# A change to a kernel

A Trainium2 kernel in raw Bass. Each change is traced through the code before it is run; then its result is given, and at the end why.

## The inputs

From the reference program:

~~~python
D_MODEL = 1024
BATCH = 1
SEQ = 512
DEPTH = 2
ATT_WIDTH = D_MODEL // 2
ATT_DIM = 64
ATT_HEADS = ATT_WIDTH // ATT_DIM
ATT_KV_HEADS = 2
KV_WIDTH = ATT_KV_HEADS * ATT_DIM
ROPE_DIM = ATT_DIM // 4
ROPE_THETA = 500000.0
CMP_BLOCK = 32
CMP_STRIDE = 16
SEL_BLOCK = 64
SEL_TOPK = 16
WINDOW = 512
Q_BLOCK = 128
FORCE_BONUS = 1.0e4
M_WIDTH = D_MODEL - ATT_WIDTH
M_HEADS = 4
M_DIM = M_WIDTH // M_HEADS
M_CHUNK = 64
M_CONV = 4
D_FF = ((8 * D_MODEL // 3 + 127) // 128) * 128
FFN_CONV = 3
RMS_EPS = 1e-6
IN_SIZES = (ATT_WIDTH, KV_WIDTH, KV_WIDTH, KV_WIDTH, KV_WIDTH, KV_WIDTH, KV_WIDTH,
            3 * ATT_HEADS, 2 * M_WIDTH, M_WIDTH, 2 * M_HEADS, M_WIDTH)
IN_COLS = sum(IN_SIZES)
kernel_name = 'hybrid_nsa_mlstm_convffn_adaln'
_drawn_inputs = setup_inputs
def setup_inputs(seed: int = 0) -> dict:
    key = jax.random.key(seed)
    ks = jax.random.split(key, 24)
    n = jax.random.normal
    L_ = DEPTH
    x = n(ks[0], (BATCH, SEQ, D_MODEL), jnp.float32)
    c = n(ks[1], (BATCH, D_MODEL), jnp.float32)
    offset = jax.random.randint(ks[2], (BATCH, 1), 0, 4096, dtype=jnp.int32)
    positions = offset + jnp.arange(SEQ, dtype=jnp.int32)[None, :]
    f_bias = jnp.linspace(3.0, 6.0, M_HEADS, dtype=jnp.float32)[None, :] + 0.1 * n(ks[3], (L_, M_HEADS))
    i_bias = 0.1 * n(ks[4], (L_, M_HEADS))
    return {
        'x': x,
        'c': c,
        'positions': positions,
        'norm1_g': 1.0 + 0.05 * n(ks[5], (L_, D_MODEL)),
        'norm2_g': 1.0 + 0.05 * n(ks[6], (L_, D_MODEL)),
        'ada_w': n(ks[7], (L_, D_MODEL, 6 * D_MODEL)) * (0.5 * D_MODEL ** -0.5),
        'ada_b': 0.02 * n(ks[8], (L_, 6 * D_MODEL)),
        'w_in': n(ks[9], (L_, D_MODEL, IN_COLS)) * D_MODEL ** -0.5,
        'cmp_pos': 0.1 * n(ks[10], (L_, 2, CMP_BLOCK, ATT_DIM)),
        'cmp_w1': n(ks[11], (L_, 2, CMP_BLOCK * ATT_DIM, ATT_DIM)) * (CMP_BLOCK * ATT_DIM) ** -0.5,
        'cmp_w2': n(ks[12], (L_, 2, ATT_DIM, ATT_DIM)) * ATT_DIM ** -0.5,
        'att_norm_g': 1.0 + 0.05 * n(ks[13], (L_, ATT_WIDTH)),
        'm_conv_w': n(ks[14], (L_, M_CONV, 2 * M_WIDTH)) * M_CONV ** -0.5,
        'm_conv_b': 0.02 * n(ks[15], (L_, 2 * M_WIDTH)),
        'm_gate_b': jnp.concatenate([i_bias, f_bias], axis=-1),
        'm_norm_g': 1.0 + 0.05 * n(ks[16], (L_, M_WIDTH)),
        'w_out': n(ks[17], (L_, D_MODEL, D_MODEL)) * D_MODEL ** -0.5,
        'ffn_up': n(ks[18], (L_, D_MODEL, 2 * D_FF)) * D_MODEL ** -0.5,
        'ffn_conv_w': n(ks[19], (L_, FFN_CONV, D_FF)) * FFN_CONV ** -0.5,
        'ffn_conv_b': 0.02 * n(ks[20], (L_, D_FF)),
        'ffn_down': n(ks[21], (L_, D_FF, D_MODEL)) * D_FF ** -0.5,
        'final_g': 1.0 + 0.05 * n(ks[22], (D_MODEL,)),
    }
def setup_inputs(seed=0):
    import zlib
    import numpy as np
    out = dict(_drawn_inputs(seed))
    spreads = {}
    factors = {'norm2_g': 2.8, 'att_norm_g': 3.295, 'm_conv_b': 8.0, 'm_norm_g': 3.756, 'ffn_conv_b': 8.0}
    for name, (base, spread) in spreads.items():
        noise = np.random.default_rng([zlib.crc32(name.encode()), seed]).standard_normal(out[name].shape)
        drawn = base * np.exp(spread * noise) if base else spread * noise
        out[name] = __import__('jax').numpy.asarray(drawn.astype(out[name].dtype))
    for name, factor in factors.items():
        out[name] = (out[name] * factor).astype(out[name].dtype)
    return out
~~~

## The kernel

This version passes the check below. Parts that the changes do not touch are left out, as marked.

~~~python
from contextlib import ExitStack
import numpy as np
import concourse.bass as bass
from concourse import mybir
dt = mybir.dt
F32, F32R, BF16 = dt.float32, dt.float32r, dt.bfloat16
ALU = mybir.AluOpType
ACT = mybir.ActivationFunctionType
AX = mybir.AxisListType
P = 128
D = 1024
T = 512
L = 2
KD = D // P
TT = T // P
F = 2816
KF = F // P
NH, DH, NG = 8, 64, 2
R = NH // NG
MH, MD = 4, 128
MC, FC = 4, 3
HALF = 8
CB, CS = 32, 16
# ... lines 24 to 31 left out
PARS = [("ada_b", 48), ("norm1_g", KD), ("norm2_g", KD), ("m_conv_w", 4 * KD), ("cmp_pos", CB),
        ("ffn_conv_b", KF), ("m_conv_b", KD), ("ffn_conv_w", 3 * KF), ("att_norm_g", KD // 2),
        ("m_norm_g", KD // 2)]
AB, N1, N2, MW, CP, FB, MB, FW, MG = (sum(n for _, n in PARS[:i]) for i in range(9))
NPAR = sum(n for _, n in PARS)
U_QKV, U_MV, U_MO, U_MQK, U_OUT, U_UP, U_DOWN, UNITS = 0, 6, 8, 10, 14, 18, 40, 52
SLOT = 2048
RAW, HI = 3, 2
AUNITS = 24
ARING = 4
# ... lines 42 to 44 left out
LOW = 32
PB = 6
# ... lines 47 to 56 stand in the diff
AOUT = 20
# ... lines 58 to 62 left out
    before = [v for v in range(u) if slot_of(v) == slot_of(u)]
    return before[-1] + 1 if before else max(v for v in range(UNITS) if slot_of(v) == slot_of(u)) - UNITS + 1
def build(nc, x, c, positions, norm1_g, norm2_g, ada_w, ada_b, w_in, cmp_pos, cmp_w1, cmp_w2,
# ... lines 66 to 68 left out
    with ctx:
        cursor = [16512]
        def place(name, shape, dtype=F32, at=None):
            size = int(np.prod(shape[1:])) * (2 if dtype == BF16 else 4)
            if at is None:
                at = cursor[0]
                cursor[0] += (size + 31) // 32 * 32
            return nc.alloc_sbuf_tensor_at(name, shape, dtype, offset=at)
# ... lines 77 to 83 stand in the diff
        w_raw = place("w_raw", [P, RAW, SLOT])
# ... lines 85 to 91 left out
        craw = [sq[:], hm[:, 2, :], late_craw[:, 0, :], late_craw[:, 1, :]]
        ident = place("ident", [P, P])
        pick = place("pick", [P, MH], F32R)
        identb = place("identb", [P, P], BF16)
        tri = place("tri", [P, P], BF16)
        triT = place("triT", [P, P], BF16)
        ones = place("ones", [P, P])
# ... lines 99 to 103 left out
        par = place("par", [P, NPAR])
        cact = place("cact", [P, KD])
        mod = place("mod", [P, 48])
        am = place("am", [P, 2, KD])
# ... lines 108 to 113 stand in the diff
        union = cursor[0]
# ... lines 115 to 120 left out
            def place(self, name, shape, dtype=F32):
                size = (int(np.prod(shape[1:])) * 4 + 31) // 32 * 32
                t = place(name, shape, dtype, at=self.at)
                self.at += size
                assert self.at <= self.stop, (name, self.at - self.stop)
                return t
# ... lines 127 to 129 left out
        qk = place("qk", [P, NJ, T], F32R, at=tok_at)
        mw = place("mw", [P, 3, T], at=tok_at)
        mws = place("mws", [P, 2, W_ALL], at=tok_at + 3 * T * 4)
        v_sw = mix.place("v_sw", [P, TT, 2, NG, DH + 1])
        v_m = mix.place("v_m", [P, TT, MH, MD + 1])
        mixt_at = mix.at
        mixt = mix.place("mixt", [P, TT, D])
# ... lines 137 to 139 left out
        mqk = mix.place("mqk", [P, 2 * MH, T])
        xab = place("xab", [P, 4, 2, CS // 2 * NCP], at=mqk_at)
        w1 = place("w1", [P, 2, CB // 2, DH], at=mqk_at + 8192)
        arow = mix.place("arow", [P, T], F32R)
        late = mix.at
        pt = mix.place("pt", [P, 2, 2, T])
# ... lines 146 to 162 left out
        over = place("over", [P, TT, HALF], at=late + 4096 + 64 + 320)
# ... lines 164 to 171 stand in the diff
        hidv = att.place("hidv", [DH, NG, 4, NCP])
        kcmp = att.place("kcmp", [P, NG, NCP])
        vcmp = att.place("vcmp", [P, NG, R, DH])
# ... lines 175 to 182 stand in the diff
        ssq2 = att.place("ssq2", [P, TT, NH + MH])
        sqj = att.place("sqj", [P, MD])
# ... lines 185 to 187 left out
        psum = ctx.enter_context(nc.psum_tensor("psum", [P, 8, T], F32))
        bank = [psum[:, i, :] for i in range(8)]
        def sem(name):
            return ctx.enter_context(nc.semaphore(name))
# ... lines 192 to 199 left out
        s_const, s_ang, s_sin = sem("s_const"), sem("s_ang"), sem("s_sin")
        s_prT, s_pall, s_cact, s_xT = sem("s_prT"), sem("s_pall"), sem("s_cact"), sem("s_xT")
        s_hi, s_lo, s_used = sem("s_hi"), sem("s_lo"), sem("s_used")
# ... lines 203 to 211 left out
        s_cv1, s_cv2, s_cv3 = sem("s_cv1"), sem("s_cv2"), sem("s_cv3")
        s_craw = sem("s_craw")
        s_rope = sem("s_rope")
        s_ift, s_ib, s_ln, s_rows, s_col, s_acol = (sem(n) for n in
                                                    ("s_ift", "s_ib", "s_ln", "s_rows", "s_col", "s_acol"))
        s_tp, s_thi, s_tev = sem("s_tp"), sem("s_thi"), sem("s_tev")
        s_hid, s_hids, s_cmp, s_cmpev = sem("s_hid"), sem("s_hids"), sem("s_cmp"), sem("s_cmpev")
        s_cS, s_csub, s_cexp, s_cT, s_cTev, s_cO, s_cev = (sem(n) for n in (
            "s_cS", "s_csub", "s_cexp", "s_cT", "s_cTev", "s_cO", "s_cev"))
# ... lines 221 to 228 stand in the diff
        s_rt2, s_mixa, s_mixm = sem("s_rt2"), sem("s_mixa"), sem("s_mixm")
        s_mT, s_mhi, s_mlo = sem("s_mT"), sem("s_mhi"), sem("s_mlo")
        s_xu = sem("s_xu")
        s_y1, s_y2, s_z, s_fv, s_fhi, s_flo = (sem(n) for n in (
            "s_y1", "s_y2", "s_z", "s_fv", "s_fhi", "s_flo"))
        s_fin, s_yT, s_yev = sem("s_fin"), sem("s_yT"), sem("s_yev")
# ... lines 235 to 250 stand in the diff
            if t < TT - 1:
# ... lines 252 to 279 left out
        def _(sp):
# ... lines 281 to 310 left out
            def load_ada(j):
                sp.wait_ge(s_aused, EARLY)
                sp.dma_start(a_slot[j % ARING].rearrange("p (k n) -> p k n", k=KD // 2), ada_rows(0, j))\
                    .then_inc(s_a[j % ARING], 16)
# ... lines 315 to 323 stand in the diff
                    sp.wait_ge(s_aused, j - 5 + 1)
                sp.dma_start(a_out[i % 5].rearrange("p (k n) -> p k n", k=KD // 2), ada_rows(0, j))\
                    .then_inc(s_e[i], 16)
            def load_next(n):
                l, j = divmod(AOUT + n, AUNITS)
                for i in range(2):
                    if n == 0:
                        sp.wait_ge(s_mixm, MH)
# ... lines 332 to 374 left out
                def beside(step):
                    if l == 0 and step == 0:
                        load_next(0)
                    for n in range(1, NEXT):
                        if l == 0 and NEXT_LOAD[n] == step:
                            load_next(n)
# ... lines 381 to 393 left out
        def _(pool):
# ... lines 395 to 414 left out
            def low(l, u):
                pool.wait_ge(s_hi, l * UNITS + u + 1)
                g.tensor_tensor(w_lo[:, slot_of(u), :], w_raw[:, slot_of(u), :],
                                w_hi[:, u % HI, :].bitcast(F32), ALU.subtract).then_inc(s_lo, 1)
# ... lines 419 to 447 left out
            for l in range(L):
                pool.wait_ge(s_ss, 2 * l + 1)
                low_by_quarters(l, 1)
# ... lines 451 to 478 stand in the diff
# ... lines 479 to 504 left out
        def _(act):
# ... lines 506 to 532 left out
            def high(l, u, n=SLOT):
                r = slot_of(u)
                before = sum(slot_of(v) == r for v in range(u))
                per = sum(slot_of(v) == r for v in range(UNITS))
                act.wait_ge(s_w[r], l * (32 * per) + 32 * (before + 1))
                act.wait_ge(s_used, l * UNITS + u - 1 + CREDIT)
                s.activation(w_hi[:, u % HI, 0:n], w_raw[:, r, 0:n], ACT.Copy).then_inc(s_hi, 1)
# ... lines 540 to 566 left out
            for l in range(L):
# ... lines 568 to 584 left out
                for u in range(U_OUT):
# ... lines 586 to 592 left out
                    if u == U_MV + 1:
                        for t in range(TT):
# ... lines 595 to 605 stand in the diff
                        for t in range(TT):
                            projected(act, l, 0, t)
                            s.activation(tok[:, 0:NH, t, :].rearrange("p h (s d) -> p h s d", s=2),
                                         bank[t].rearrange("p (h s d) -> p h s d", h=NH, s=1)
                                         .broadcast_to([P, NH, 2, DH]), ACT.Copy).then_inc(s_qev, 1)
# ... lines 611 to 618 stand in the diff
                                s.activation(craw[c8 - MH], bank[c8 % 4], ACT.Copy).then_inc(s_craw, 1)
                    if u == U_MQK:
# ... lines 621 to 627 left out
                    if u == U_MQK + 1:
# ... lines 629 to 633 left out
                        s.activation(fe[:], fe[:], ACT.Ln, bias=ones[0:MH, 0:1]).then_inc(s_ln, 1)
                        for t in range(TT):
# ... lines 636 to 671 stand in the diff
                                 scale=par[:, MG + c8:MG + c8 + 1]).then_inc(s_mhi, 1)
                for h in range(MH + 1):
                    if h < MH:
                        for j in range(TT):
# ... lines 676 to 680 left out
# ... lines 681 to 687 stand in the diff
# ... lines 688 to 730 left out
        def _(dve):
# ... lines 732 to 762 left out
# ... lines 763 to 768 stand in the diff
                                axis=AX.X, op=ALU.add).then_inc(s_ms, 1)
# ... lines 770 to 772 left out
                v.tensor_tensor(diag[:], ident[:].unsqueeze(1).broadcast_to([P, TT, P]),
                                ms[:].unsqueeze(2).broadcast_to([P, TT, P]), ALU.mult).then_inc(s_dg, 1)
# ... lines 775 to 878 left out
            for l in range(L):
# ... lines 880 to 948 left out
                for n in range(4):
# ... lines 950 to 979 stand in the diff
                for r in range(R):
# ... lines 981 to 993 left out
                for t in range(TT):
# ... lines 995 to 1016 stand in the diff
# ... lines 1017 to 1021 left out
                gates = gat[:].rearrange("p t (h b) -> p t h b", b=3)
# ... lines 1023 to 1028 left out
                for t in range(TT):
                    dve.wait_ge(s_cO, l * TT + t + 1)
                    v.tensor_tensor(mixt[:, t, 0:T].rearrange("p (h d) -> p h d", h=NH),
# ... lines 1032 to 1069 stand in the diff
                                           scalar=par[:, MG + c8:MG + c8 + 1], in1=h_hi[:, c8, :].bitcast(F32),
                                           op0=ALU.mult, op1=ALU.subtract).then_inc(s_mlo, 1)
                def head_out(h):
                    for e in range(2):
                        dve.wait_ge(s_mO, l * 8 + 2 * h + e + 1)
                        ps = bank[6 + e][:, 0:2 * (MD + 1)].rearrange("p (t d) -> p t d", t=2)
# ... lines 1076 to 1089 left out
                for h in range(MH):
                    for j in range(TT):
# ... lines 1092 to 1094 left out
                            dve.wait_ge(s_mO, l * 8 + 2 * (h - 1))
# ... lines 1096 to 1106 stand in the diff
                        dve.wait_ge(s_rt2, l * 2 + 1)
                        v.reciprocal(ssq2[:, :, 0:NH], ssq2[:, :, 0:NH])
                        dve.drain()
                        for t in range(TT):
                            o3 = mixt[:, t, 0:T].rearrange("p (h d) -> p h d", h=NH)
# ... lines 1112 to 1169 left out
        def _(pe):
# ... lines 1171 to 1298 left out
            for l in range(L):
# ... lines 1300 to 1365 left out
                def compressed_outputs(t):
                    pe.wait_ge(s_cTev, l * 2 + (2 if t >= 2 else t // 2 + 1))
                    for g in range(NG):
                        last = m(bank[C_BANK[t]][:, g * R * DH:(g + 1) * R * DH], pT[:, t, g, :],
                                 vcmp[:, g].rearrange("p r d -> p (r d)"), start=True, stop=True)
# ... lines 1371 to 1409 stand in the diff
                    for n in ((0,), (), (1, 2), (3, 4))[kk]:
# ... lines 1411 to 1414 left out
                def beside_mqk(i, kk):
# ... lines 1416 to 1431 left out
                    else:
# ... lines 1433 to 1442 stand in the diff
                token_unit(l, U_MO + 1, 512, beside_mo2)
                for i in range(4):
# ... lines 1445 to 1448 left out
                    else:
# ... lines 1450 to 1524 stand in the diff
                    if z >= 3:
                        pe.wait_ge(s_mWS, l * 16 + z - 2)
                    ps, bc = pair(z % 3)
                    m(ps[:, 0:n], mqk[:, MH + h, j * P:(j + 1) * P], mqk[:, h, j * P:T], start=True, stop=True)
                    m(bc[:, 0:n], pick[:, h:h + 1].broadcast_to([P, P]), arow[:, j * P:T], start=True, stop=False)
                    m(bc[:, 0:P], identb[:], triT[:], start=False, stop=True).then_inc(s_mS, 1)
# ... lines 1531 to 1543 left out
# ... lines 1544 to 1552 stand in the diff
# ... lines 1553 to 1651 left out
~~~

## The check

Each version is built for the chip and then run in the instruction-level simulator with its race detector on. The run must end, and the outputs must be finite and agree with the reference within bounds. A version can fail by a data race, a semaphore race, a deadlock, NaN or inf, wrong values, a read of memory that it has not written, or a refusal by the build. The simulator fills memory that was never written with NaN and refuses most reads of bytes that still belong to an earlier tile.

## Change 1, to the kernel above

~~~diff
--- before.py
+++ after.py
@@ -47,10 +47,17 @@
 NJ = 16
 J_K, J_X = 8, 12
 T_BANK = (4, 5, 7, 6)
-NW = NH * TT
-BH = 2
-NB = NH // BH
-BW = BH * TT
+BLOCKS = [(t, g) for t in range(TT) for g in range(NG)]
+NBLK = len(BLOCKS)
+STEPS = [(b, kb) for b, (t, g) in enumerate(BLOCKS) for kb in range(t + 1)]
+NZ = len(STEPS)
+FIRST = [STEPS.index((b, 0)) for b in range(NBLK)]
+LAST = [STEPS.index((b, t)) for b, (t, g) in enumerate(BLOCKS)]
+MAXES = [(b, h) for b in range(NBLK) for h in range(R)]
+WHOLE = 16
+NE = WHOLE + 2 * (len(MAXES) - WHOLE)
+MAX_A = {0: 16, 1: 17, 2: 18, 3: 19, 4: 20, 5: 22, 6: 23, 7: 24, 8: 26, 9: 27, 10: 28, 11: 29, 12: 30, 13: 31}
+MAX_B = {4: 21, 7: 25}
 W_OFF = [0, 512, 896, 1152]
 W_ALL = 1280
 AIN = 12
@@ -77,7 +84,8 @@
         xT = place("xT", [P, KD, T])
         qm = place("qm", [P, NH, T], F32R, at=cursor[0])
         h_hi = place("h_hi", [P, KD, T], F32R)
-        ot = place("ot", [DH + 1, 2, T], at=cursor[0])
+        t12 = place("t12", [P, 2, 2, R, DH], at=cursor[0])
+        sqb = place("sqb", [P, R, DH], at=cursor[0] + 4 * 4 * T)
         late_craw = place("late_craw", [P, 2, T], at=cursor[0] + 2 * 4 * T)
         h_lo = place("h_lo", [P, KD, T], F32R)
         raw_at = cursor[0]
@@ -108,6 +116,8 @@
         cos = place("cos", [P, TT, 2, HALF])
         sin = place("sin", [P, TT, 2, HALF])
         cmask = place("cmask", [P, TT, NCP])
+        branch = place("branch", [P, 2])
+        own = place("own", [P, R])
         gate_b = place("gate_b", [MH, L, 2])
         ada_at = cursor[0]
         a_raw = place("a_raw", [P, 2, SLOT])
@@ -164,8 +174,6 @@
         att = Region(ada_at, union)
         ib, fb, fe, brow = (att.place(n, [MH, T]) for n in ("ib", "fb", "fe", "brow"))
         mrow = fe
-        t12 = place("t12", [P, 2, 2, TT, DH], at=ada_at)
-        sqb = place("sqb", [P, TT, DH], at=ada_at + 4096)
         gat = att.place("gat", [P, TT, NGATE])
         csc = place("csc", [P, TT, NH, NCP], at=hm_at)
         hidk = att.place("hidk", [DH, NG, NCP])
@@ -175,8 +183,8 @@
         w2 = att.place("w2", [DH, 2, DH])
         cmx = att.place("cmx", [P, TT, NH])
         csum = att.place("csum", [P, TT, NH])
-        nmx = att.place("nmx", [P, NB, TT, BH, 2])
-        coef = att.place("coef", [P, 2, TT])
+        nmx = att.place("nmx", [P, NBLK, 2 * R])
+        coef = att.place("coef", [P, 2, R])
         acol = att.place("acol", [P, 2, TT, MH])
         den = att.place("den", [P, 2, 2])
         ssq = att.place("ssq", [P, TT, NH + MH])
@@ -221,8 +229,7 @@
         s_gat = sem("s_gat")
         s_S, s_nm, s_ST, s_exp, s_PV = (sem(n) for n in ("s_S", "s_nm", "s_ST", "s_exp", "s_PV"))
         s_nr, s_nrow = sem("s_nr"), sem("s_nrow")
-        s_qm0, s_qm = sem("s_qm0"), sem("s_qm")
-        s_oev, s_oT = sem("s_oev"), sem("s_oT")
+        s_qm = sem("s_qm")
         s_gated, s_comb, s_asq = sem("s_gated"), sem("s_comb"), sem("s_asq")
         s_mS, s_mW, s_mWS = sem("s_mS"), sem("s_mW"), sem("s_mWS")
         s_mO, s_mev = sem("s_mO"), sem("s_mev")
@@ -235,16 +242,13 @@
         block = ctx.enter_context(nc.Block())
         def pair(i):
             return bank[2 * i], bank[2 * i + 1]
-        CONV_AT = {3: MH, 5: MH + 2}
+        CONV_AT = {2: (MH, 2), 4: (MH, 1), 6: (MH, 0), 7: (MH + 2, 2), 9: (MH + 2, 1), 10: (MH + 2, 0)}
         C_BANK = (6, 7, 4, 5)
-        def score_bank(w):
-            return 4 if w < BW and w % 2 else 6
-        BESIDE, AHEAD = (0, 2, 3, 5, 7, 8, 8, 8, 8), (1, 0, 1, 1, 1, 0, 0, 0)
-        def beside(z):
-            b, i = z // BW + 1, z % BW
-            return range(b * BW + BESIDE[i], b * BW + BESIDE[i + 1]) if b < NB else range(0)
-        def done_beside(z):
-            return BW + sum(len(beside(i)) for i in range(z + 1))
+        def max_events(m):
+            return (m,) if m < WHOLE else (2 * m - WHOLE, 2 * m - WHOLE + 1)
+        def block_q(tile, b):
+            t, gr = BLOCKS[b]
+            return tile[:, gr * R:(gr + 1) * R, t * P:(t + 1) * P]
         def unit_used(eng, l, u):
             eng.wait_ge(s_used, l * UNITS + (u + 1 + CREDIT))
         def projected(eng, l, group, t):
@@ -315,9 +319,9 @@
             def load_out(j):
                 i = j - AIN
                 if i < 2:
-                    sp.wait_ge(s_ST, NW)
+                    sp.wait_ge(s_ST, NZ)
                 elif i == 2:
-                    sp.wait_ge(s_asq, NH)
+                    sp.wait_ge(s_asq, NBLK)
                 elif i < 5:
                     sp.wait_ge(s_mS, MH * TT)
                 else:
@@ -451,28 +455,27 @@
                 g.memset(v_sw[:, :, :, :, DH:DH + 1], 1.0)
                 g.memset(v_m[:, :, :, MD:MD + 1], 1.0)
                 pool.drain().then_inc(s_vone, 1)
-                for u in range(2, 16):
-                    if u == U_OUT + 1:
-                        unit_used(pool, l, U_OUT - 1)
-                        for h in range(BH, NH):
-                            q = qk[:, h, :].bitcast(F32)
-                            g.tensor_tensor(qm[:, h, :], q, ones[:, 0:1].broadcast_to([P, T]), ALU.mult)\
-                                .then_inc(s_qm, 1)
+                for u in range(2, 15):
                     if u in (4, 5):
                         low_part(l, u, 4 * 288)
                     else:
                         low(l, u)
-                for h in range(NH):
-                    pool.wait_ge(s_gated, l * NH + h + 1)
-                    o3 = mixt[:, :, h * DH:(h + 1) * DH]
+                unit_used(pool, l, U_OUT - 1)
+                for b in range(2, NBLK):
+                    g.tensor_tensor(block_q(qm, b), block_q(qk, b).bitcast(F32),
+                                    ones[:, 0:1].unsqueeze(2).broadcast_to([P, R, P]), ALU.mult).then_inc(s_qm, 1)
+                for b, (t, gr) in enumerate(BLOCKS):
+                    pool.wait_ge(s_gated, l * NBLK + b + 1)
+                    o3 = mixt[:, t, gr * R * DH:(gr + 1) * R * DH].rearrange("p (h d) -> p h d", h=R)
                     for br in range(2):
-                        g.tensor_tensor(o3, o3, t12[:, h % 2, br], ALU.add)
+                        g.tensor_tensor(o3, o3, t12[:, b % 2, br], ALU.add)
                         if br == 0:
                             pool.drain()
                     pool.drain()
-                    if h >= 1:
-                        pool.wait_ge(s_asq, l * NH + h)
+                    if b >= 1:
+                        pool.wait_ge(s_asq, l * NBLK + b)
                     g.tensor_tensor(sqb[:], o3, o3, ALU.mult).then_inc(s_comb, 1)
+                low(l, 15)
                 for q in range(4):
                     for c8 in (2 * q, 2 * q + 1):
                         if c8 < KD - 2:
@@ -595,11 +598,6 @@
                             projected(act, l, 3, t)
                             s.activation(v_m[:, t, :, 0:MD], bank[t].rearrange("p (h d) -> p h d", h=MH), ACT.Copy)\
                                 .then_inc(s_mvev, 1)
-                    if u == U_MQK + 3:
-                        act.wait_ge(s_col, l + 1)
-                        cols = bank[6][:, 0:2 * TT * MH].rearrange("p (i t h) -> p i t h", i=2, t=TT)
-                        s.activation(acol[:, 0], cols[:, 0], ACT.Copy)
-                        s.activation(acol[:, 1], cols[:, 1], ACT.Exp, scale=-1.0).then_inc(s_acol, 1)
                     if u < U_OUT - 1:
                         high(l, u + 2, n=width(u + 2))
                     if u == 1:
@@ -611,8 +609,8 @@
                     if u >= U_MQK:
                         unit_used(act, l, u)
                         if u == U_OUT - 1:
-                            s.activation(qm[:, 0:BH, :], qk[:, 0:BH, :].bitcast(F32), ACT.Copy)\
-                                .then_inc(s_qm0, 1)
+                            for b in range(2):
+                                s.activation(block_q(qm, b), block_q(qk, b).bitcast(F32), ACT.Copy)
                         for c8 in (2 * (u - U_MQK), 2 * (u - U_MQK) + 1):
                             conv_first(c8)
                             if c8 >= MH:
@@ -636,36 +634,34 @@
                             act.wait_ge(s_csub, l * TT + t + 1)
                             s.activation(csc[:, t], csc[:, t], ACT.Exp).then_inc(s_cexp, 1)
                 def max_rows(b):
-                    act.wait_ge(s_nr, l * NB + b + 1)
-                    if b:
-                        act.wait_ge(s_qm, l * (NH - BH) + BH * b)
-                    else:
-                        act.wait_ge(s_qm0, l + 1)
-                    s.activation(qm[DH:DH + 2, BH * b:BH * (b + 1), :], psum[DH:DH + 2, 6:6 + BH, :], ACT.Copy)\
-                        .then_inc(s_nrow, 1)
+                    act.wait_ge(s_nr, l * NBLK + b + 1)
+                    if b >= 2:
+                        act.wait_ge(s_qm, l * (NBLK - 2) + b - 1)
+                    rows = bank[4 + b if b < 2 else 2 * (FIRST[b] % 2)][DH:DH + 2 * R, 0:P]
+                    for h in range(R):
+                        last = s.activation(block_q(qm, b)[DH:DH + 2 * R, h, :], rows, ACT.Copy,
+                                            scale=own[DH:DH + 2 * R, h:h + 1])
+                    last.then_inc(s_nrow, 1)
+                act.drain()
                 max_rows(0)
-                def evacuate(h):
-                    act.wait_ge(s_PV, l * NW + TT * h + TT)
-                    if h:
-                        act.wait_ge(s_oT, l * NH + h)
-                    s.activation(ot[:], psum[0:DH + 1, 4:6, :], ACT.Copy).then_inc(s_oev, 1)
-                for z in range(NW):
-                    if z % TT == 1 and z > TT:
-                        evacuate(z // TT - 1)
-                    if z % BW == BW - 1 and z < NW - 1:
-                        max_rows(z // BW + 1)
-                    if z == 2:
-                        high(l, U_OUT + 1)
-                    if z == 20:
+                max_rows(1)
+                for z, (b, kb) in enumerate(STEPS):
+                    if z == 13:
                         for c8 in range(2, 2 * MH):
                             conv_silu(c8)
-                    n = (TT - z % TT) * P
-                    act.wait_ge(s_ST, l * NW + z + 1)
+                    if z == 15:
+                        high(l, U_OUT + 1)
+                    act.wait_ge(s_ST, l * NZ + z + 1)
                     if z >= 2:
-                        act.wait_ge(s_PV, l * NW + z - 1)
-                    s.activation(pt[:, z % 2, :, 0:n], psum[:, 2 * (z % 2):2 * (z % 2) + 2, 0:n], ACT.Exp)\
-                        .then_inc(s_exp, 1)
-                evacuate(NH - 1)
+                        act.wait_ge(s_PV, l * NZ + z - 1)
+                    s.activation(pt[:, z % 2], psum[:, 2 * (z % 2):2 * (z % 2) + 2, :], ACT.Exp).then_inc(s_exp, 1)
+                    if z + 2 < NZ and STEPS[z + 2][1] == 0:
+                        max_rows(STEPS[z + 2][0])
+                act.wait_ge(s_col, l + 1)
+                cols = bank[6][:, 0:2 * TT * MH].rearrange("p (i t h) -> p i t h", i=2, t=TT)
+                s.activation(acol[:, 0], cols[:, 0], ACT.Copy)
+                s.activation(acol[:, 1], cols[:, 1], ACT.Exp, scale=-1.0).then_inc(s_acol, 1)
+                act.drain()
                 def mixer_high(c8):
                     act.wait_ge(s_mT, l * KD + c8 + 1)
                     s.activation(h_hi[:, c8, :], bank[c8 % 4], ACT.Copy,
@@ -681,7 +677,7 @@
                             s.activation(mw[:, z % 3, 0:n], pair(z % 3)[1][:, 0:n], ACT.Exp,
                                          bias=acol[:, 0, j, h:h + 1]).then_inc(s_mW, 1)
                     if h == 1:
-                        act.wait_ge(s_asq, l * NH + NH)
+                        act.wait_ge(s_asq, l * NBLK + NBLK)
                         s.activation(ssq2[:, :, 0:NH], ssq[:, :, 0:NH], ACT.Sqrt, bias=eps[:, 0:1],
                                      scale=1.0 / DH).then_inc(s_rt2, 1)
                     if h == MH:
@@ -763,6 +759,11 @@
             for i in range(4):
                 last = v.tensor_copy(par_all[:, i, 0:tile_rows[i]], bank[7][:, i * P:i * P + tile_rows[i]])
             last.then_inc(s_pall, 1)
+            dve.wait_ge(s_const, 1)
+            v.tensor_reduce(out=branch[:], in_=ident[:, DH:DH + 2 * R].rearrange("p (h b) -> p b h", b=2),
+                            axis=AX.X, op=ALU.add)
+            v.tensor_reduce(out=own[:], in_=ident[:, DH:DH + 2 * R].rearrange("p (h b) -> p h b", b=2),
+                            axis=AX.X, op=ALU.add)
             def rstd(n):
                 dve.wait_ge(s_ss, n + 1)
                 v.tensor_reduce(out=ms[:], in_=bank[7][:, 0:3 * TT].rearrange("p (s t) -> p t s", t=TT),
@@ -950,30 +951,32 @@
                     dve.wait_ge(s_thi, l * (NJ - 4) + n + 1)
                     v.tensor_tensor(qk[0:DH, J_X + n, :], bank[T_BANK[n]][0:DH, :], qk[0:DH, J_K + n, :].bitcast(F32),
                                     ALU.subtract)
-                    row = DH + n // NG
-                    v.tensor_copy(qk[DH:P, J_X + n, :], ident[DH:P, row:row + 1].broadcast_to([DH, T]))\
+                    br = n // NG
+                    v.tensor_copy(qk[DH:P, J_X + n, :], branch[DH:P, br:br + 1].broadcast_to([DH, T]))\
                         .then_inc(s_tev, 1)
                 for h in range(NH):
                     dve.wait_ge(s_thi, l * (NJ - 4) + 4 + h + 1)
                     low = qk[DH:P, h, :]
                     v.scalar_tensor_tensor(out=low, in0=bank[T_BANK[h % 4]][DH:P, :], scalar=DH ** -0.5,
                                            in1=low.bitcast(F32), op0=ALU.mult, op1=ALU.subtract).then_inc(s_tev, 1)
+                def conv_tap(c0, k):
+                    sh = MC - 1 - k
+                    for c8 in (c0, c0 + 1):
+                        if k == 2 and c0 >= MH:
+                            dve.wait_ge(s_craw, l * MH + c8 - MH + 1)
+                        elif k == 2:
+                            dve.wait_ge(s_cv1, l * 2 * MH + c8 + 1)
+                        last = v.scalar_tensor_tensor(
+                            out=mqk[:, c8, sh:T], in0=(bank[c8 % 4] if c0 < MH else craw[c8 - MH])[:, 0:T - sh],
+                            scalar=par[:, MW + k * KD + c8:MW + k * KD + c8 + 1], in1=mqk[:, c8, sh:T],
+                            op0=ALU.mult, op1=ALU.add)
+                        if k == 0:
+                            last.then_inc(s_cv2, 1)
+                    if k:
+                        dve.drain()
                 def conv_rest(c0):
                     for k in (2, 1, 0):
-                        sh = MC - 1 - k
-                        for c8 in (c0, c0 + 1):
-                            if k == 2 and c0 >= MH:
-                                dve.wait_ge(s_craw, l * MH + c8 - MH + 1)
-                            elif k == 2:
-                                dve.wait_ge(s_cv1, l * 2 * MH + c8 + 1)
-                            last = v.scalar_tensor_tensor(
-                                out=mqk[:, c8, sh:T], in0=(bank[c8 % 4] if c0 < MH else craw[c8 - MH])[:, 0:T - sh],
-                                scalar=par[:, MW + k * KD + c8:MW + k * KD + c8 + 1], in1=mqk[:, c8, sh:T],
-                                op0=ALU.mult, op1=ALU.add)
-                            if k == 0:
-                                last.then_inc(s_cv2, 1)
-                        if k:
-                            dve.drain()
+                        conv_tap(c0, k)
                 conv_rest(0)
                 dve.wait_ge(s_cmp, l + 1)
                 v.tensor_copy(kcmp[:].rearrange("p g n -> p (g n)"), bank[5][:, 0:NG * NCP])
@@ -995,22 +998,6 @@
                     v.tensor_tensor(csc[:, t], csc[:, t], cmx[:, t, :].unsqueeze(2).broadcast_to([P, NH, NCP]),
                                     ALU.subtract).then_inc(s_csub, 1)
                 conv_rest(2)
-                dve.wait_ge(s_ln, l + 1)
-                one = ones[0:MH, 0:1].broadcast_to([MH, T])
-                v.scalar_tensor_tensor(out=fb[:], in0=fb[:], scalar=0.0, in1=fe[:], op0=ALU.min, op1=ALU.subtract)
-                dve.drain()
-                v.tensor_tensor_scan(brow[:], one, fb[:], 0.0, ALU.mult, ALU.add)
-                dve.drain()
-                v.tensor_tensor(ib[:], ib[:], brow[:], ALU.subtract)
-                dve.drain()
-                v.tensor_tensor_scan(fb[:], one, ib[:], -3.0e38, ALU.mult, ALU.max)
-                dve.drain()
-                v.tensor_tensor(mrow[:], brow[:], fb[:], ALU.add)
-                v.tensor_scalar(arow[0:MH, :], fb[:], -1.0, None, ALU.mult)
-                dve.drain()
-                v.scalar_tensor_tensor(out=arow[LOW:LOW + MH, :], in0=fb[:], scalar=-1.0,
-                                       in1=arow[0:MH, :].bitcast(F32), op0=ALU.mult, op1=ALU.subtract)
-                dve.drain().then_inc(s_rows, 1)
                 dve.wait_ge(s_cexp, l * TT + TT)
                 v.tensor_reduce(out=csum[:], in_=csc[:], axis=AX.X, op=ALU.add)
                 dve.drain()
@@ -1032,38 +1019,69 @@
                                     bank[C_BANK[t]].rearrange("p (h d) -> p h d", h=NH),
                                     csum[:, t, :].unsqueeze(2).broadcast_to([P, NH, DH]), ALU.mult)\
                         .then_inc(s_cev, 1)
-                def maxima(w):
-                    h, t = w // TT, w % TT
-                    b, n = score_bank(w), (t + 1) * P
-                    dve.wait_ge(s_S, l * NW + w + 1)
-                    v.tensor_reduce(out=nmx[:, h // BH, t, h % BH, :], in_=psum[:, b:b + 2, 0:n],
-                                    axis=AX.X, op=ALU.max, negate=True).then_inc(s_nm, 1)
-                for w in range(BW):
-                    maxima(w)
-                def gated(h):
-                    dve.wait_ge(s_oT, l * NH + h + 1)
-                    ps = psum[:, 6:8, 0:TT * (DH + 1)].rearrange("p b (t d) -> p b t d", t=TT)
+                def gate_scan():
+                    dve.wait_ge(s_ln, l + 1)
+                    one = ones[0:MH, 0:1].broadcast_to([MH, T])
+                    v.scalar_tensor_tensor(out=fb[:], in0=fb[:], scalar=0.0, in1=fe[:], op0=ALU.min, op1=ALU.subtract)
+                    dve.drain()
+                    v.tensor_tensor_scan(brow[:], one, fb[:], 0.0, ALU.mult, ALU.add)
+                    dve.drain()
+                    v.tensor_tensor(ib[:], ib[:], brow[:], ALU.subtract)
+                    dve.drain()
+                    v.tensor_tensor_scan(fb[:], one, ib[:], -3.0e38, ALU.mult, ALU.max)
+                    dve.drain()
+                    v.tensor_tensor(mrow[:], brow[:], fb[:], ALU.add)
+                    v.tensor_scalar(arow[0:MH, :], fb[:], -1.0, None, ALU.mult)
+                    dve.drain()
+                    v.scalar_tensor_tensor(out=arow[LOW:LOW + MH, :], in0=fb[:], scalar=-1.0,
+                                           in1=arow[0:MH, :].bitcast(F32), op0=ALU.mult, op1=ALU.subtract)
+                    dve.drain().then_inc(s_rows, 1)
+                def maxima(m):
+                    b, h = MAXES[m]
+                    t, gr = BLOCKS[b]
+                    n = (t + 1) * P
+                    for i, e in enumerate(max_events(m)):
+                        dve.wait_ge(s_S, l * NE + e + 1)
+                        if m < WHOLE:
+                            out, src = nmx[:, b, 2 * h:2 * h + 2], bank[6 + e % 2][:, 0:2 * n]\
+                                .rearrange("p (b n) -> p b n", b=2)
+                        else:
+                            out, src = nmx[:, b, 2 * h + i:2 * h + i + 1], bank[6 + e % 2][:, 0:n]
+                        v.tensor_reduce(out=out, in_=src, axis=AX.X, op=ALU.max, negate=True).then_inc(s_nm, 1)
+                for m in range(WHOLE):
+                    maxima(m)
+                def gated(b):
+                    t, gr = BLOCKS[b]
+                    dve.wait_ge(s_PV, l * NZ + LAST[b] + 1)
+                    ps = psum[:, 4:6, 0:R * (DH + 1)].rearrange("p b (h d) -> p b h d", h=R)
                     v.reciprocal(coef[:], ps[:, :, :, DH])
                     dve.drain()
-                    v.tensor_tensor(coef[:], coef[:], gates[:, :, h, 1:3].rearrange("p t b -> p b t"), ALU.mult)
+                    v.tensor_tensor(coef[:], coef[:],
+                                    gates[:, t, gr * R:(gr + 1) * R, 1:3].rearrange("p h b -> p b h"), ALU.mult)
                     dve.drain()
-                    if h >= 2:
-                        dve.wait_ge(s_comb, l * NH + h - 1)
-                    v.tensor_tensor(t12[:, h % 2], ps[:, :, :, 0:DH],
-                                    coef[:].unsqueeze(3).broadcast_to([P, 2, TT, DH]), ALU.mult)\
+                    if b >= 2:
+                        dve.wait_ge(s_comb, l * NBLK + b - 1)
+                    v.tensor_tensor(t12[:, b % 2], ps[:, :, :, 0:DH],
+                                    coef[:].unsqueeze(3).broadcast_to([P, 2, R, DH]), ALU.mult)\
                         .then_inc(s_gated, 1)
-                def squares(h):
-                    dve.wait_ge(s_comb, l * NH + h + 1)
-                    v.tensor_reduce(out=ssq[:, :, h], in_=sqb[:], axis=AX.X, op=ALU.add).then_inc(s_asq, 1)
-                for z in range(NW):
-                    for w in beside(z):
-                        maxima(w)
+                def squares(b):
+                    t, gr = BLOCKS[b]
+                    dve.wait_ge(s_comb, l * NBLK + b + 1)
+                    v.tensor_reduce(out=ssq[:, t, gr * R:(gr + 1) * R], in_=sqb[:], axis=AX.X, op=ALU.add)\
+                        .then_inc(s_asq, 1)
+                for z, (b, kb) in enumerate(STEPS):
+                    if z in MAX_A:
+                        maxima(MAX_A[z])
+                    if z == LAST[b]:
+                        gated(b)
+                    if z in MAX_B:
+                        maxima(MAX_B[z])
                     if z in CONV_AT:
-                        conv_rest(CONV_AT[z])
-                    if z % TT == 0 and z:
-                        gated(z // TT - 1)
-                        if z > TT:
-                            squares(z // TT - 2)
+                        conv_tap(*CONV_AT[z])
+                    if z == 14:
+                        gate_scan()
+                    if z == LAST[b] and b >= 1:
+                        squares(b - 1)
                 def mixer_low(c8):
                     dve.wait_ge(s_mhi, l * KD + c8 + 1)
                     v.scalar_tensor_tensor(out=h_lo[:, c8, :], in0=bank[c8 % 4],
@@ -1096,11 +1114,8 @@
                         v.scalar_tensor_tensor(out=mws[:, h % 2, W_OFF[j]:W_OFF[j] + n],
                                                in0=pair(z % 3)[0][:, 0:n], scalar=MSCALE, in1=mw[:, z % 3, 0:n],
                                                op0=ALU.mult, op1=ALU.mult).then_inc(s_mWS, 1)
-                        if z == 1:
-                            gated(NH - 1)
                         if z == 3:
-                            squares(NH - 2)
-                            squares(NH - 1)
+                            squares(NBLK - 1)
                         if j == 1 and h >= 1:
                             head_out(h - 1)
                     if h == 1:
@@ -1371,39 +1386,35 @@
                     last.then_inc(s_cO, 1)
                 def gate_columns():
                     pe.wait_ge(s_rows, l + 1)
-                    pe.wait_ge(s_cev, l * TT + 1)
+                    pe.wait_ge(s_nm, l * NE + NE)
                     for i, rows in enumerate((ib, mrow)):
                         for t in range(TT):
                             last = m(bank[6][:, i * 16 + t * MH:i * 16 + (t + 1) * MH],
                                      rows[:, t * P:(t + 1) * P], ident[0:MH, 0:MH], start=True, stop=True)
                     last.then_inc(s_col, 1)
-                def scores(w, after_head=None):
-                    h, t = w // TT, w % TT
-                    b, n = score_bank(w), (t + 1) * P
-                    if w == 0:
-                        pe.wait_ge(s_cev, l * TT + TT)
-                        pe.wait_ge(s_acol, l + 1)
-                    elif after_head is not None:
-                        pe.wait_ge(s_gated, l * NH + after_head + 1)
-                    elif w >= BW:
-                        if w == BW:
-                            pe.wait_ge(s_nrow, l * NB + 1)
-                        pe.wait_ge(s_nm, l * NW + w)
-                    elif w >= 2:
-                        pe.wait_ge(s_nm, l * NW + w - 1)
-                    for br in range(2):
-                        ps = bank[b + br]
-                        m(ps[:, 0:n], qk[:, h, t * P:(t + 1) * P], qk[:, J_K + 2 * br + h // R, 0:n],
-                          start=True, stop=False)
-                        last = m(ps[:, t * P:n], identb[:], tri[:], start=False, stop=True)
-                    last.then_inc(s_S, 1)
+                def maxima(n):
+                    b, h = MAXES[n]
+                    t, gr = BLOCKS[b]
+                    keys, q = (t + 1) * P, qk[:, gr * R + h, t * P:(t + 1) * P]
+                    for i, e in enumerate(max_events(n)):
+                        if e < 2:
+                            pe.wait_ge(s_cev, l * TT + TT)
+                        else:
+                            pe.wait_ge(s_nm, l * NE + e - 1)
+                        if n < WHOLE:
+                            ps = bank[6 + e % 2][:, 0:2 * keys].rearrange("p (b n) -> p b n", b=2)
+                            m(ps, q, qk[:, J_K + gr:J_K + gr + 3:2, 0:keys], start=True, stop=False)
+                            last = m(ps[:, :, t * P:keys], identb[:], tri[:].unsqueeze(1).broadcast_to([P, 2, P]),
+                                     start=False, stop=True)
+                        else:
+                            ps = bank[6 + e % 2]
+                            m(ps[:, 0:keys], q, qk[:, J_K + 2 * i + gr, 0:keys], start=True, stop=False)
+                            last = m(ps[:, t * P:keys], identb[:], tri[:], start=False, stop=True)
+                        last.then_inc(s_S, 1)
                 def max_rows(b):
-                    pe.wait_ge(s_nm, l * NW + (b + 1) * BW)
-                    for h in range(BH):
-                        for t in range(TT):
-                            last = m(bank[6 + h][DH:DH + 2, t * P:(t + 1) * P], nmx[:, b, t, h, :], ident[:],
-                                     start=True, stop=True)
-                    last.then_inc(s_nr, 1)
+                    pe.wait_ge(s_nm, l * NE + max_events(R * b + R - 1)[-1] + 1)
+                    m(bank[4 + b if b < 2 else 2 * (FIRST[b] % 2)][DH:DH + 2 * R, 0:P], nmx[:, b, :], ident[:],
+                      start=True, stop=True).then_inc(s_nr, 1)
                 def beside_mo1(kk):
                     if kk == 0:
                         gate_rows()
@@ -1433,10 +1444,8 @@
                         if kk in (1, 2):
                             compressed_outputs(2 * (kk - 1))
                             compressed_outputs(2 * (kk - 1) + 1)
-                        if kk == 3:
-                            gate_columns()
-                        for w in ((), (), (), (), (0,), (1,), (2, 3), (4, 5))[kk]:
-                            scores(w)
+                        for n in range(3 * kk - 9, 3 * kk - 6) if kk >= 3 else ():
+                            maxima(n)
                 token_unit(l, U_MV, 512, beside_ada(U_MV))
                 token_unit(l, U_MV + 1, 512, beside_ada(U_MV + 1))
                 token_unit(l, U_MO, 512, beside_mo1)
@@ -1450,75 +1459,56 @@
                         pe.wait_ge(s_cv2, l * 2 * MH + 2 * i - 2)
                     column_unit(u, (bank[2 * i % 4], bank[(2 * i + 1) % 4]), KD, h_of, True, True,
                                 between=lambda kk: beside_mqk(i, kk))
-                for w in range(6, BW):
-                    scores(w)
+                maxima(WHOLE - 1)
                 max_rows(0)
+                max_rows(1)
                 def key_scores(z):
-                    h, kb = z // TT, z % TT
-                    n, g = (TT - kb) * P, h // R
+                    b, kb = STEPS[z]
+                    t, gr = BLOCKS[b]
                     keys = slice(kb * P, (kb + 1) * P)
                     if z == 0:
+                        pe.wait_ge(s_craw, l * MH + 2)
+                    if z == 1:
                         pe.wait_ge(s_craw, l * MH + MH)
-                    if z % BW == 0:
-                        pe.wait_ge(s_nrow, l * NB + z // BW + 1)
-                    if z == 0:
-                        pe.wait_ge(s_qm0, l + 1)
-                    elif kb == 0 and h >= BH:
-                        pe.wait_ge(s_qm, l * (NH - BH) + h - BH + 1)
+                    if kb == 0:
+                        pe.wait_ge(s_nrow, l * NBLK + b + 1)
                     if z >= 2:
-                        pe.wait_ge(s_exp, l * NW + z - 1)
+                        pe.wait_ge(s_exp, l * NZ + z - 1)
                     for br in range(2):
-                        ps = bank[2 * (z % 2) + br]
-                        q = qk[:, h, kb * P:T]
-                        m(ps[:, 0:n], qk[:, J_K + 2 * br + g, keys], q, start=True, stop=False)
-                        m(ps[:, 0:n], qk[:, J_X + 2 * br + g, keys], qm[:, h, kb * P:T],
-                          start=False, stop=False)
-                        last = m(ps[:, 0:P], identb[:], triT[:], start=False, stop=True)
+                        ps = bank[2 * (z % 2) + br].rearrange("p (h q) -> p h q", h=R)
+                        m(ps, qk[:, J_K + 2 * br + gr, keys], block_q(qk, b), start=True, stop=False)
+                        last = m(ps, qk[:, J_X + 2 * br + gr, keys], block_q(qm, b), start=False, stop=kb < t)
+                        if kb == t:
+                            last = m(ps, identb[:], triT[:].unsqueeze(1).broadcast_to([P, R, P]),
+                                     start=False, stop=True)
                     last.then_inc(s_ST, 1)
                 def values(z):
-                    h, kb = z // TT, z % TT
-                    pe.wait_ge(s_exp, l * NW + z + 1)
-                    if kb == 0:
-                        if h == 0:
-                            pe.wait_ge(s_nm, l * NW + BW)
-                        else:
-                            pe.wait_ge(s_oev, l * NH + h)
+                    b, kb = STEPS[z]
+                    t, gr = BLOCKS[b]
+                    if kb == 0 and b:
+                        pe.wait_ge(s_gated, l * NBLK + b)
                     for br in range(2):
-                        last = m(bank[4 + br][0:DH + 1, kb * P:T], v_sw[:, kb, br, h // R, :],
-                                 pt[:, z % 2, br, 0:(TT - kb) * P], start=(kb == 0), stop=(kb == TT - 1),
-                                 skip_group_check=True)
+                        for h in range(R):
+                            last = m(bank[4 + br][:, h * (DH + 1):(h + 1) * (DH + 1)],
+                                     pt[:, z % 2, br, h * P:(h + 1) * P], v_sw[:, kb, br, gr, :],
+                                     start=(kb == 0 and h == 0), stop=(kb == t), skip_group_check=True)
                     last.then_inc(s_PV, 1)
-                def outputs(h):
-                    pe.wait_ge(s_oev, l * NH + h + 1)
-                    z = TT * (h + 1)
-                    if z < NW and len(beside(z)):
-                        pe.wait_ge(s_nm, l * NW + done_beside(z))
-                    elif z == NW - BW:
-                        pe.wait_ge(s_nrow, l * NB + NB)
-                    else:
-                        pe.wait_ge(s_gated, l * NH + h)
-                    for br in range(2):
-                        for t in range(TT):
-                            last = nc.tensor.transpose(bank[6 + br][:, t * (DH + 1):(t + 1) * (DH + 1)],
-                                                       ot[:, br, t * P:(t + 1) * P], ident[0:DH + 1, 0:DH + 1])
-                    last.then_inc(s_oT, 1)
                 pe.wait_ge(s_vone, l + 1)
                 key_scores(0)
                 key_scores(1)
-                for z in range(NW):
-                    ahead = AHEAD[z % BW]
-                    for w in beside(z)[:ahead]:
-                        scores(w)
-                    if z + 2 < NW:
+                for z in range(NZ):
+                    if z in MAX_A:
+                        maxima(MAX_A[z])
+                    pe.wait_ge(s_exp, l * NZ + z + 1)
+                    if z + 2 < NZ and STEPS[z + 2][1] == 0:
+                        max_rows(STEPS[z + 2][0])
+                    values(z)
+                    if z in MAX_B:
+                        maxima(MAX_B[z])
+                    if z + 2 < NZ:
                         key_scores(z + 2)
-                    for w in beside(z)[ahead:]:
-                        scores(w, z // TT - 1 if z > TT and z % TT == 1 else None)
-                    if z // BW + 1 < NB and z % BW == TT + 1:
-                        pe.wait_ge(s_gated, l * NH + z // TT)
-                        max_rows(z // BW + 1)
-                    values(z)
-                    if z % TT == 0 and z:
-                        outputs(z // TT - 1)
+                    if z == NZ - 2:
+                        gate_columns()
                 def sources(z):
                     h, j = z // TT, z % TT
                     n = (TT - j) * P
@@ -1544,9 +1534,8 @@
                 pe.wait_ge(s_cv3, l * 2 * MH + 2 * MH)
                 for z in range(MH * TT):
                     if z == 2:
-                        outputs(NH - 1)
-                    if z == TT + 1:
-                        pe.wait_ge(s_gated, l * NH + NH)
+                        pe.wait_ge(s_gated, l * NBLK + NBLK)
+                        pe.wait_ge(s_acol, l + 1)
                     sources(z)
                     if z % TT == 1 and z > TT:
                         head_values(z // TT - 1)
~~~

### Trace

1. The hunks in order.
   - Constants: NW/BH/NB/BW give way to BLOCKS, STEPS, FIRST, LAST, MAXES, NE, MAX_A, MAX_B.
   - SBUF: `ot` goes. `t12` and `sqb` move over `h_lo`. `branch [P, 2]` and `own [P, R]` are added. `nmx` and `coef` are reshaped.
   - Semaphores: s_qm0, s_oev, s_oT go. The CONV_AT, `max_events` and `block_q` helpers change.
   - SP: load_out waits change to NZ and NBLK.
   - Pool: `qm` copies and the combine run per block; `low(l, 15)` moves after the combine.
   - ScalarE: acol moves to the end; `max_rows` uses scale=own; exp covers a 512-wide step.
   - VectorE: reduces produce branch and own; conv_tap, gate_scan, maxima, gated, squares change.
   - TensorE: maxima, max_rows, key_scores and values change; the output transposes go.

2. The tables. BLOCKS has 8 entries. Steps per block are 1,1,2,2,3,3,4,4, so NZ = 20. FIRST = 0,1,2,4,6,9,12,16 and LAST = 0,1,3,5,8,11,15,19. MAXES has 32 entries and NE = 16 + 32 = 48. Whole maxima m < 16 are blocks 0 to 3, t ≤ 1, so two branches of at most 256 keys fill one bank of 512 fp32. That width fits.

3. Does each `max_rows(b)` on TensorE come after its maxima? For b >= 2 it is issued at z = FIRST[b] - 2; blocks 0 and 1 come before the loop, after `maxima(WHOLE - 1)`. Block 4 at z = 4 needs m = 19, issued at z = 3. Block 5 at z = 7 needs 23, issued at 6. Block 6 at 10 needs 27, at 9. Block 7 at 14 needs 31, at 13. MAX_B supplies 21 at z = 4 and 25 at z = 7, so the order is unbroken. VectorE handles the same m at the same z. No cycle appears: `values` at a new block waits `s_gated` ≥ b, and gated(b-1) runs at LAST[b-1], needing only earlier s_PV.

4. PSUM for max rows. Blocks 0 and 1 use banks 4 and 5; later ones use bank 2*(FIRST % 2). FIRST[b] = z + 2 has the parity of z, and TensorE has waited `s_exp` ≥ z + 1 before `max_rows`, so exp has left those banks. ScalarE copies the rows before signalling `s_nrow`, which key_scores(FIRST[b]) waits. In banks 4/5, values(0) follows exp 0, which ScalarE issues after max_rows(0) and (1). For block 1's bank 5 rows the same order holds through s_nrow 2, which key_scores(1) waits. Closed.

5. Accumulation in `values`: four heads occupy columns h*65 to h*65+64 of one bank, with `start=(kb == 0 and h == 0)`. The Trainium skill's PSUM page states that the first matmul's flag clears the bits of the whole bank on the written quadrants, and later matmuls without it overwrite where the bit is clear. Heads 1 to 3 at kb = 0 therefore overwrite, and kb > 0 accumulates. The columns are disjoint. Sound.

6. Space over `h_lo`: t12 is 2*2*4*64*4 = 4096 B at offset 0, late_craw spans 4096 to 8192, sqb is 1024 B at 8192. No overlap; h_lo is 16384 B. Its projection readers finish before the combine, through `unit_used(pool, l, U_OUT - 1)` and the s_PV chain. The t12 double buffer is held by `s_comb` ≥ b - 1, and sqb by `s_asq` ≥ b.

7. The mask arithmetic. `nmx` column 2h + br becomes PSUM row 64 + 2h + br. ScalarE writes rows 64..71 of qm head h, scaled by `own[DH:DH + 2 * R, h:h + 1]`. For the right result own[64 + 2h + br, h] must be 1 for both br, for four h. `branch` must pick row 64 + 2h + br for its br. J_X rows 72..127 are zero through branch, so the leftover q values there contribute nothing.

8. Who fills those two tables? For branch: `out=branch[:], in_=ident[:, DH:DH + 2 * R].rearrange("p (h b) -> p b h", b=2), axis=AX.X`. The slice is 8 columns, 64 to 71; the view is [128, 2, 4]; X reduces h, giving [128, 2]. branch is [P, 2]. It matches, and branch[64 + 2h + br, br] = 1.

9. For own: `out=own[:], in_=ident[:, DH:DH + 2 * R].rearrange("p (h b) -> p b h", b=2)`, the same view. The view is again [128, 2, 4], and reducing X leaves 2 results per partition, while `own = place("own", [P, R])` has 4. Could b=2 make four groups? No: b=2 fixes the middle axis at 2 and h at 4; four groups of two would need the h axis in the middle. So the reduction names 4 output elements for 2 results. This is the only instruction that fills own.

10. What follows from that? The operand shapes of one instruction disagree: output [128, 4] against a reduced input [128, 2]. This is visible when the instruction is created. If it were emitted, the Trainium skill's page on write accounting says a VectorE program that writes fewer elements than its destination promises hangs. If only two columns were written, own[:, 2:4] would be unwritten, read by max_rows as a scale, and columns 0 and 1 would carry the branch pattern and give wrong maxima. No reading leaves own correct.

11. Remaining places, briefly. `gate_scan` runs at VectorE z = 14 before `gate_columns` at TensorE z = 18, which waits `s_rows`. gate_columns waits `s_nm` ≥ 48 before taking bank 6; acol then gates the mLSTM through `s_acol`. conv_tap ends at z = 10, before ScalarE's conv_silu at 13. The moved `low(l, 15)` waits s_hi for unit 15, which ScalarE posts at z = 15 without needing the combine's end. The GPSIMD copies are SBUF only.

12. Weighing: the schedule, banks and slots hold in the printed lines. The fault is the own reduction, present in every build and met before anything runs. A shape check in the builder is the expected first stop; a hang, a read of unwritten own, or wrong values come only if that check is lacking. The forecast is a refusal by the build.

Verdict before the run: the build refuses it (chance of passing: 4 in 100).

### Result

The version passed the check. It also gave the right result on a Trainium2 chip.

## Why change 1 passed

A near version failed with a data race:

~~~text
RaceCondition: Single-core race (core 0)
WRITE(qm_50) without proper synchronization with prior op WRITE(qm_50) which is Activation instruction #101, but this WRITE is only synchronized with Activation instructions through #95.
Prior Instruction I-1445 : ACT Activation wait:S[s_used]>=16 out=[dt.float32r@qm_50_set:[[4096, 128], [512, 4], [1, 128]]] in=[dt.float32@qk_88_set:[[8192, 128], [512, 4], [1, 128]], 0, 1, 0] func=ActivationFunctionType.Copy 
[cut]
~~~

From that version to this one:

~~~diff
--- before.py
+++ after.py
@@ -643,4 +643,5 @@
                                             scale=own[DH:DH + 2 * R, h:h + 1])
                     last.then_inc(s_nrow, 1)
+                act.drain()
                 max_rows(0)
                 max_rows(1)
@@ -661,4 +662,5 @@
                 s.activation(acol[:, 0], cols[:, 0], ACT.Copy)
                 s.activation(acol[:, 1], cols[:, 1], ACT.Exp, scale=-1.0).then_inc(s_acol, 1)
+                act.drain()
                 def mixer_high(c8):
                     act.wait_ge(s_mT, l * KD + c8 + 1)
@@ -1490,5 +1492,5 @@
                             last = m(bank[4 + br][:, h * (DH + 1):(h + 1) * (DH + 1)],
                                      pt[:, z % 2, br, h * P:(h + 1) * P], v_sw[:, kb, br, gr, :],
-                                     start=(kb == 0), stop=(kb == t), skip_group_check=True)
+                                     start=(kb == 0 and h == 0), stop=(kb == t), skip_group_check=True)
                     last.then_inc(s_PV, 1)
                 pe.wait_ge(s_vone, l + 1)
~~~

The easiest place to break is ScalarE writing `qm` twice. At `u == U_OUT - 1` it copies blocks 0 and 1 with `s.activation(block_q(qm, b), block_q(qk, b).bitcast(F32), ACT.Copy)`, which has no `then_inc`. `max_rows(0)` and `max_rows(1)` then overwrite partitions 64 to 71 of those blocks. The wait on `s_qm` covers only `if b >= 2`, and `s_qm0` is gone. The `act.drain()` before `max_rows(0)` is what orders the two writes.

The near version lacked that line. Its prior instruction, `I-1445`, is an Activation Copy from `qk` to `qm` shaped 4 by 128 and waiting `s_used` >= 16, likely block 0's copy in layer 0. The later write, likely in `max_rows(0)`, was synchronized only through Activation #95, not #101. The rule comes from the message: issue order on ScalarE did not count as completion. The Trainium skill's PSUM page says a drain waits until the engine is fully idle. TensorE is covered too, since `s_nrow` is posted after the drain.

The `start` flag is a separate risk, not run alone. With `start=(kb == 0)`, each head would clear the bank's bits, so at kb = 1 heads 0 to 2 would overwrite their partial sums. `kb == 0 and h == 0` avoids that, by the same page.

The trace in hindsight. Step 9 went wrong. It says "the same view" for both reduces, carrying the first line's pattern to the second. The view that fills `own` must keep h in the middle, `"p (h b) -> p h b"`: [128, 4, 2], reduced over b to [128, 4], the shape of `own`. The pass on simulator and chip bears this out. Then own[64 + 2h + br, h] = 1, as step 7 required. Rereading the two rearrange strings letter by letter would have shown it. Step 10's shape mismatch, hang and unwritten columns fall with it, and so do the fault and the forecast of step 12. Step 3 is inexact where it says that `gated` needs only earlier `s_PV`: from b = 2 on it also waits for `s_comb`, which step 6 does mention and which closes no cycle.

No step visited the real risk. Step 4 followed the max rows through PSUM, but never asked what orders ScalarE's write of `qm` against its own earlier copy. The printed `act.drain()` and the copy without an increment show both question and answer. The second drain, between writing `acol` and its use as ScalarE's `bias`, was also passed over. Step 5 was right about the `start` flag.

To carry over. When a change removes a semaphore between two writes of one buffer on ScalarE, look for the drain or wait that orders them. Before calling two neighbouring lines identical, compare their access patterns letter by letter.
